# A change to a kernel

A Trainium2 kernel in raw Bass. Each change is traced through the code before it is run; then its result is given, and at the end why.

## The inputs

From the reference program:

~~~python
D_MODEL = 1024
BATCH = 1
SEQ = 512
DEPTH = 2
NSA_HEADS = 8
NSA_GROUPS = 2
NSA_HPG = NSA_HEADS // NSA_GROUPS
NSA_DK = 64
NSA_DV = 64
CMP_BLOCK = 32
CMP_STRIDE = 16
SLC_BLOCK = 64
N_SELECT = 16
WINDOW = 512
MLA_HEADS = 8
MLA_NOPE = 64
MLA_ROPE = 32
MLA_V = 64
MLA_Q_RANK = 384
MLA_KV_RANK = 256
ROPE_THETA = 10000.0
D_FF = 2816
N_MOD = 9
Q_BLOCK = 128
NORM_EPS = 1e-6
IN_SPLITS = (
    NSA_HEADS * NSA_DK,
    NSA_GROUPS * NSA_DK,
    NSA_GROUPS * NSA_DV,
    NSA_GROUPS * NSA_DK,
    NSA_GROUPS * NSA_DV,
    NSA_GROUPS * NSA_DK,
    NSA_GROUPS * NSA_DV,
    3 * NSA_HEADS,
    MLA_Q_RANK,
    MLA_KV_RANK,
    MLA_ROPE,
    2 * D_MODEL,
)
IN_TOTAL = sum(IN_SPLITS)
DEPTH_2 = 1
N_BRANCH = 4
BRANCH_WIDTH = 512
ML_HEADS = 4
ML_DK = 128
ML_DV = 128
FX_HEADS = 4
FX_DH = 128
LRU_WIDTH = 512
LRU_BLOCKS = 8
LRU_BLOCK = 64
CONV_WIDTH = 4
LRU_C = 8.0
GLA_HEADS = 4
GLA_DK = 64
GLA_DV = 128
GLA_RANK = 16
GLA_TAU = 16.0
D_FF_2 = 4 * D_MODEL
CHUNK = 64
def setup_inputs(seed=0):
    out = dict(first_inputs(seed))
    for name, value in second_inputs(seed + 1).items():
        if name != "x":
            out[name + "_2"] = value
    return out
def setup_inputs(seed=0):
    import zlib
    import numpy as np
    out = dict(_drawn_inputs(seed))
    spreads = {}
    factors = {'mla_q_norm': 8.0, 'mla_kv_norm': 3.878, 'fx_qnorm_g_2': 2.933, 'fx_knorm_g_2': 2.751}
    for name, (base, spread) in spreads.items():
        noise = np.random.default_rng([zlib.crc32(name.encode()), seed]).standard_normal(out[name].shape)
        drawn = base * np.exp(spread * noise) if base else spread * noise
        out[name] = __import__('jax').numpy.asarray(drawn.astype(out[name].dtype))
    for name, factor in factors.items():
        out[name] = (out[name] * factor).astype(out[name].dtype)
    return out
~~~

## The kernel

This version passes the check below. Parts that the changes do not touch are left out, as marked.

~~~python
S = 512
DM = 1024
FF1 = 22
FF2 = 32
NRAW = 5
NW = 3
AHEAD = 2
CHUNK_FF = 11
def chunks(n, step):
    return [(a, min(step, n - a)) for a in range(0, n, step)]
def plan():
    t, side = [], []
    def fm(name, nk, c):
        for k0, n in chunks(nk, 8):
            t.append((name, k0, n, c * 128, 128, True))
            if side:
                t.append(side.pop(0))
    def pair(n0, c0, n1, c1):
        t.append((n0, 0, 8, c0 * 128, 128, True))
        t.append((n1, 0, 8, c1 * 128, 128, True))
# ... lines 21 to 29 stand in the diff
                else:
                    fm(g, 8, j)
                    if u:
                        fm(u, 8, j)
            for m in range(8):
                for k0, nk in chunks(n, 8):
                    t.append((d, a + k0, nk, m * 128, 128, True))
                    if side:
                        t.append(side.pop(0))
        t.extend(side)
# ... lines 40 to 47 stand in the diff
        ffn(f"g1{l}", f"u1{l}", f"d1{l}", FF1, l == 0)
        pair(f"inA{l}", 0, f"inA{l}", 1)
        for c in range(2, 8):
            fm(f"inA{l}", 8, c)
        for c in range(4):
            for x in "kv":
                t.append((f"c1{x}{l}", 0, 1, c * 1024, 1024, False))
# ... lines 55 to 125 left out
        self.sem, self.n, self.at, self.counted = sem, 0, {}, False
    def up(self, *keys, frees=None):
        self.n += 1
        for k in keys + ((("free", frees),) if frees else ()):
            if self.counted:
                assert self.at[k] >= self.n, k
            else:
                self.at[k] = self.n
        return self.sem, 1
# ... lines 135 to 137 left out
    def now(self):
        return self.sem, self.n
# ... lines 140 to 144 left out
    def wait_ge(self, sem, n):
        if self.seen.get(sem.name, 0) < n:
            self.seen[sem.name] = n
            if self.eng is not None:
                self.eng.wait_ge(sem, n)
# ... lines 150 to 158 left out
    def get(self, name, k0, c0):
        t = self.todo[self.i]
        assert (t[0], t[1], t[3]) == (name, k0, c0), (t, name, k0, c0)
        self.i += 1
        return self.i - 1
# ... lines 164 to 188 left out
def program(nc, A, OUT):
# ... lines 190 to 192 left out
    ALU, ACT, AX = mybir.AluOpType, mybir.ActivationFunctionType, mybir.AxisListType
    MUL, ADD, SUB, MAX, MIN = ALU.mult, ALU.add, ALU.subtract, ALU.max, ALU.min
    todo = plan()
    cols, ncol = columns()
    slot, before, split = {}, {}, [i for i, t in enumerate(todo) if t[5]]
    for j, i in enumerate(split):
        slot[i], before[i] = j % NW, split[j - NW] if j >= NW else None
# ... lines 200 to 203 left out
    def sb(ctx, name, shape, dt=F32):
        return ctx.enter_context(nc.sbuf_tensor(f"s_{name}", shape, dt))
    ps = [top.enter_context(nc.psum_tensor(f"ps{i}", [128, 512], F32)) for i in range(8)]
    cst = sb(top, "cst", [128, ncol])
    x = sb(top, "x", [128, 8, 512])
    raw = [sb(top, f"raw{i}", [128, 1024]) for i in range(NRAW)]
    wh = [sb(top, f"wh{i}", [128, 1024], F32R) for i in range(NW)]
    wl = [sb(top, f"wl{i}", [128, 1024], F32R) for i in range(NW)]
    uh = sb(top, "uh", [128, 8, 512], F32R)
    ul = sb(top, "ul", [128, 8, 512], F32R)
    acc = sb(top, "acc", [128, 512])
    tmp = [sb(top, f"tmp{i}", [128, 512]) for i in range(4)]
    mod = sb(top, "mod", [128, 144])
    small = sb(top, "small", [128, 96])
    with ExitStack() as c:
        fh = sb(c, "fh", [128, CHUNK_FF, 512], F32R)
        fl = sb(c, "fl", [128, CHUNK_FF, 512], F32R)
# ... lines 221 to 226 stand in the diff
            vt = sb(c1, "vt", [128, 4, 256])
            gt = sb(c1, "gt", [128, 4, 24])
            pcT = sb(c1, "pcT", [128, 4, 2, 128])
            vc = sb(c1, "vc", [128, 4, 128])
            kc = sb(c1, "kc", [128, 64])
            dist = sb(c1, "dist", [128, 512])
# ... lines 233 to 290 left out
    ident, ones = col("ident", 0, 128), col("ones", 0, 128)
    kv = [[mq[:, 2 * i + j, :] for j in range(2)] for i in range(2)]
    hv, hk = mq[0:64, 7, 0:128], mq[:, 7, 128:160]
    hrep, sm = (mq[:, 7, a:a + n].rearrange("p (a b) -> p a b", b=32) for a, n in ((160, 128), (288, 96)))
    bcmp, pc, p5 = (mk[:, 2 * i:2 * i + 2, :].rearrange("p a b -> p (a b)") for i in range(3))
    ckv, rope = oB[:, 0:2, :], oB[:, 2:4, :]
    cq, acc2 = mq[:, 4:7, :], mk[:, 7, :]
    v31 = lambda ap: ap.rearrange("p (h n) -> p h n", n=32)[:, :, 0:31]
# ... lines 299 to 304 stand in the diff
        return wh[slot[i]][:, k * w:(k + 1) * w]
    def w_lo(i, k):
        w = todo[i][4]
        return wl[slot[i]][:, k * w:(k + 1) * w]
    def sem(name):
        return top.enter_context(nc.semaphore(name))
    s_raw = [sem(f"raw_landed{i}") for i in range(NRAW)]
    s_const, s_out = sem("constants_landed"), sem("out_written")
    tables_at = {}
# ... lines 314 to 320 stand in the diff
        return s_table, 16 * tables_at.get(name, 0)
    bank_of = {}
    def bank(g):
        return ps[bank_of[g]]
    stages = [("f10", "g10", "u10", "d10", FF1), ("f20", "g20", "u20", "d20", FF1), ("f11", "g11", "u11", "d11", FF1),
# ... lines 326 to 330 left out
    def tensor_engine(pe, TE):
        tiles = Tiles(todo)
        ring = [list(range(8)), 0]
        in_bank, gate_now = {}, {}
        def take(g, b=None):
            if b is None:
                b = ring[0][ring[1] % len(ring[0])]
                ring[1] += 1
            last = in_bank.get(b)
            in_bank[b] = g
            bank_of[g] = b
            if last is not None:
                for s in (s_act, s_dve):
                    if ("free", last) in s.at:
                        pe.wait_ge(*s["free", last])
            return ps[b]
        def get(name, k0, c0):
            i = tiles.get(name, k0, c0)
            if todo[i][5]:
                pe.wait_ge(*s_lo["lo", i])
            else:
                pe.wait_ge(*landed(i))
            return i
# ... lines 354 to 361 left out
        def fm(g, name, nk, c, h, l, key, k0=0, r0=0):
            o = take(g)
            for a, n in chunks(nk, 8):
                i = get(name, k0 + a, c * 128)
                for j in range(n):
                    k = a + j
                    pe.wait_ge(*s_dve[(*key, r0 + k)])
# ... lines 369 to 376 stand in the diff
                a = three(o0[:, :], i0, k, uh[:, k, :], ul[:, k, :], k == 0, k == 7)
                b = three(o1[:, :], i1, k, uh[:, k, :], ul[:, k, :], k == 0, k == 7)
            a.then_inc(*s_pe.up(("w", i0), ("ps", g0)))
            b.then_inc(*s_pe.up(("w", i1), ("ps", g1)))
        def tm(g, name, nk, w, per, h, l, key):
            os = [take((g, b)) for b in range(4)]
            for k0, n in chunks(nk, per):
                i = get(name, k0, 0)
                for b in range(4):
                    o = os[b][:, 0:w]
                    for j in range(n):
# ... lines 388 to 391 left out
                        ins = TE.matmul(o, h[:, k, sl(b)], w_lo(i, j), start=False, stop=k == nk - 1)
                    done = [("ps", (g, b))] if k0 + n == nk else []
                    if b == 3 or done:
                        ins.then_inc(*s_pe.up(*done, *([("w", i)] if b == 3 else [])))
        def sums(o, at, ap):
            for b in range(4):
                ins = TE.matmul(o[:, at + b:at + b + 1], ap[:, sl(b)], ones[:, 0:1], start=True, stop=True)
            return ins
        def row(g, dg):
            o = take(g)
            for b in range(4):
                pe.wait_ge(*s_dve["diag", g, b])
                ins = TE.matmul(o[:, sl(b)], ones, dg[:, sl(b)], start=True, stop=True)
            ins.then_inc(*s_pe.up(("ps", g)))
        def norm(st, parts, dg):
            for j, (ap, wait) in enumerate(parts):
                o = take(("ms", st, j))
# ... lines 409 to 421 stand in the diff
                            fm(("u", st, jj), u, 8, jj, uh, ul, ("u", st))
                for m in range(8):
                    fm(("d", st, a0, m), d, n, m, fh, fl, ("h", st), a0, a0)
            while tiles.side:
                side()
            s_pe.mark(("end", st))
        def tail(st):
            return [(acc, s_pool["sq", st]), (tmp[1], s_act["tail", st])]
        def scores(g, b, q, k, L):
            o = take(("S", g), b)
            TE.matmul(o[:, 0:L], q, k, start=True, stop=True).then_inc(*s_pe.up(("ps", ("S", g))))
        def turn(g, b, p, L):
            o = take(("T", g), b)
            pe.wait_ge(*s_dve["p", g])
            for j in range(L // 128):
                ins = TE.transpose(o[:, sl(j)], p[:, sl(j)], ident)
            ins.then_inc(*s_pe.up(("ps", ("T", g))))
        def mix(l):
            st = f"m{l}"
            pe.wait_ge(*CONST)
# ... lines 442 to 449 left out
            for j8 in range(4):
                t = [get(f"c1{n}{l}", 0, j8 * 1024) for n in "kv"]
                for jj in range(8):
                    j = 8 * j8 + jj
                    for i in range(2):
                        pe.wait_ge(*s_dve["kv", st, i])
                        src = kv[i][j // 16].rearrange("p (n s) -> p n s", s=16)[:, j // 16:j // 16 + 31, j % 16]
                        ins = TE.matmul(o[32 * i:32 * i + 31, 0:128], src, raw[t[i] % NRAW][:, sl(jj)], start=j == 0, stop=j == 31)
                ins.then_inc(*s_pe.up(("raw", t[0]), ("raw", t[1]), *([("ps", ("c1", st))] if j8 == 3 else [])))
# ... lines 459 to 463 left out
            TE.transpose(o[:, 0:64], hv, ident[0:64, 0:64]).then_inc(*s_pe.up(("ps", ("hT", st))))
# ... lines 465 to 469 left out
            TE.matmul(o[:, 128:256], mq[:, 7, 160:288], raw[i % NRAW][:, 128:256], start=True, stop=True).then_inc(*s_pe.up(("raw", i), ("ps", ("c2", st))))
# ... lines 471 to 473 left out
            for i in range(4):
                o = take(("cs", st, i))
                for hh in range(4):
                    ins = TE.matmul(o[:, 64 * hh:64 * hh + 64], oA[:, hh, sl(i)], kc[:], start=True, stop=True)
# ... lines 478 to 490 left out
            for i in range(4):
                o = take(("pT", st, i))
                pe.wait_ge(*s_pool["p5", st])
                for g in range(2):
                    ins = TE.transpose(o[:, sl(g)], p5[:, 256 * i + 128 * g:256 * i + 128 * g + 128], ident)
# ... lines 496 to 508 left out
            for t in range(len(units) + 6):
# ... lines 510 to 523 left out
                if 0 <= t - 6 < len(units):
                    n = t - 6
                    kind, h, i, br, g = units[n]
                    pair = ("o", st, kind, h if kind == "nsa" else h // 2)
# ... lines 528 to 533 left out
                    for j in range(i + 1):
                        v = vt[:, j, 128 * br + 64 * g:128 * br + 64 * g + 64] if kind == "nsa" else mv[:, j, 64 * h:64 * h + 64]
                        ins = TE.matmul(o, v, mT[n % 3][:, sl(j)], start=kind == "mla" and j == 0, stop=j == i and (kind == "mla" or br == 1))
# ... lines 537 to 547 left out
        def gate(c, b):
# ... lines 549 to 554 left out
            ins = three(o[:, :], i, 2 * k + 1, uh[:, 2 * k + 1, :], ul[:, 2 * k + 1, :], False, k == 3)
# ... lines 556 to 563 left out
        def head_norm(br, sq, c):
            fill(c, 4)
            o = take(("hs", br))
            for h in range(4):
                pe.wait_ge(*s_pool["hsq", br, h])
                ins = sums(o, 4 * h, sq[:, h, :])
# ... lines 570 to 581 left out
        def second():
# ... lines 583 to 591 left out
            for j in range(4):
                ins = TE.transpose(o[:, 4 * j:4 * j + 4], lai[:, sl(j)], ident[0:4, 0:4])
# ... lines 594 to 623 left out
            for i in range(8):
                pe.wait_ge(*s_pool["xsq", i])
                ins = sums(o, 4 * i, xsq[:, i, :])
# ... lines 627 to 636 left out
            for j in range(4):
                ins = TE.transpose(o[:, 4 * j:4 * j + 4], ffx[32:36, sl(j)], ident[32:36, 32:36])
# ... lines 639 to 645 left out
            for t in range(16 + 6):
# ... lines 647 to 651 left out
                if 0 <= t - 6 < 16:
# ... lines 653 to 657 left out
                    for j in range(i + 1):
                        ins = TE.matmul(bank(("xo", h))[:, sl(i)], xv[:, j, sl(h)], xT[n % 3][:, sl(j)], start=j == 0, stop=j == i)
# ... lines 660 to 683 left out
            for j in range(2):
                o = take(("la", j))
                TE.matmul(o[:], raw[i % NRAW][96:112, sl(j)], rows[96:112, :], start=True, stop=True).then_inc(
# ... lines 687 to 692 left out
            for i in range(2):
                o = take(("kT", i))
                pe.wait_ge(*s_dve["kd", i])
                for j in range(4):
                    ins = TE.transpose(o[:, sl(j)], ghs[:, 2 + i, sl(j)], ident)
                ins.then_inc(*s_pe.up(("ps", ("kT", i))))
            fill(c)
            pe.wait_ge(*s_dve["gv"])
            for i in range(2):
                pe.wait_ge(*s_act["kdT", i])
                os = [take(("ds", i, p)) for p in range(2)]
                for n in range(7):
                    p0 = 64 * (n % 2)
                    for g in range(2):
                        h = 2 * i + g
                        ins = TE.matmul(os[n % 2][64 * g:64 * g + 64, sl(n // 2)], gE[p0:p0 + 64, i, 128 * (n // 2) + 64 * g:128 * (n // 2) + 64 * g + 64],
                                        gv[p0:p0 + 64, n // 2, sl(h)], start=True, stop=True)
                ins.then_inc(*s_pe.up(("ps", ("ds", i))))
                fill(c)
            for h in range(4):
# ... lines 713 to 715 left out
                for j in range(4):
                    ins = TE.matmul(o[:, sl(j)], gqk[p0:p0 + 64, 2 + i, sl(j)], gqk[p0:p0 + 64, i, sl(j)], start=True, stop=True)
                ins.then_inc(*s_pe.up(("ps", ("gS", h))))
# ... lines 719 to 722 left out
                for j in range(4):
                    TE.matmul(o[:, sl(j)], gv[:, j, sl(h)], tmp[h][:, sl(j)], start=True, stop=False)
                    for n in (2 * j, 2 * j + 1):
                        ins = TE.matmul(o[:, 64 * n:64 * n + 64], gst[p0:p0 + 64, i, n, :], gqk[p0:p0 + 64, i, 64 * n:64 * n + 64],
                                        start=False, stop=n == 2 * j + 1)
                ins.then_inc(*s_pe.up(("ps", ("go", h))))
            head_norm(3, gqk, c)
            s_pe.mark(("end", "gl"))
            merge(3, c)
            for m in range(8):
# ... lines 733 to 749 stand in the diff
            ffn(f"f2{l}")
        o = take(("fs", 0))
        pe.wait_ge(*s_pool["sq", "s"])
        sums(o, 0, acc)
        pe.wait_ge(*s_pool["sq fin"])
        sums(o, 4, more).then_inc(*s_pe.up(("ps", ("fs", 0))))
        o = take(("fs", 1))
        pe.wait_ge(*s_act["tail", "s"])
        sums(o, 0, tmp[1]).then_inc(*s_pe.up(("ps", ("fs", 1))))
        o = take(("fs", 2))
        pe.wait_ge(*s_act["tail fin"])
# ... lines 761 to 766 left out
    def scalar_engine(act, SC):
        tiles = Tiles(todo)
        rounded = [0]
        def get(name, k0, c0, ahead=AHEAD):
            i = tiles.get(name, k0, c0)
            while rounded[0] <= min(i + ahead, len(todo) - 1):
                t = rounded[0]
                rounded[0] += 1
                if todo[t][5]:
                    n = todo[t][2] * todo[t][4]
                    act.wait_ge(*landed(t))
                    if before[t] is not None:
                        act.wait_ge(*s_pe["w", before[t]])
                    SC.activation(wh[slot[t]][:, 0:n], raw[t % NRAW][:, 0:n], ACT.Copy).then_inc(*s_hi.up(("hi", t)))
            return i
# ... lines 782 to 792 left out
        def fm_pair(n0, c0, n1, c1):
            get(n0, 0, c0 * 128)
            get(n1, 0, c1 * 128, 1)
# ... lines 796 to 798 left out
        def copy(g, dst, src, key, scale=1.0):
            act.wait_ge(*s_pe["ps", g])
            SC.activation(dst, src, ACT.Copy, scale=scale).then_inc(*s_act.up(key, frees=g))
        def apply(st, n, dst, scale, shift=None, before_k=None):
            for k in range(n):
                if before_k:
                    before_k(k)
                t0 = tmp[k % 4]
                act.wait_ge(*s_dve["ap", st, k])
                SC.activation(t0[:], t0[:], ACT.Identity, bias=0.0 if shift is None else shift(k), scale=scale(k)).then_inc(*s_act.up(("af", st, k)))
                act.wait_ge(*s_act.now())
                SC.activation(dst[:, k, :], t0[:], ACT.Copy).then_inc(*s_act.up(("uh", st, k)))
        def square(st, m, dst):
            act.wait_ge(*s_dve["x", st, m])
            act.wait_ge(*s_pool["sq", st, 5])
            SC.activation(dst[:], x[:, m, :], ACT.Square).then_inc(*s_act.up(("tail", st)))
        def norm(st):
            q = MOD[st]
            apply(st, 8, uh, lambda k: mod[:, q + 8 + k:q + 9 + k], lambda k: mod[:, q + k:q + k + 1])
        def ffn(st, after, first=False):
            _, g, u, d, nf = stages[st]
            tiles.side = list(ADA.get(st, []))
            for a0, n in chunks(nf, CHUNK_FF):
# ... lines 822 to 837 stand in the diff
                        act.wait_ge(*s_pe["ps", ("d", st, a0 - CHUNK_FF, 7)])
                    SC.activation(fh[:, j, :], s[:], ACT.Copy).then_inc(*s_act.up(("hh", st, jj)))
                for m in range(8):
                    fm(d, n, m, a0, st)
                    if a0 + n == nf and st == "f21":
                        act.wait_ge(*s_dve["x", after, m])
                        if m == 0:
                            SC.activation(more[:], x[:, 0, :], ACT.Square, scale=col("fin")).then_inc(*s_act.up(("fin", 0)))
                        elif m < 7:
                            if m > 2:
                                act.wait_ge(*s_pool["fin", m - 2])
                            SC.activation(tmp[2 + m % 2][:], x[:, m, :], ACT.Square, scale=col("fin", m)).then_inc(*s_act.up(("fin", m)))
            if after:
                square(after, 7, tmp[1])
            if st == "f21":
                act.wait_ge(*s_pool["fin", 5])
                SC.activation(tmp[3][:], x[:, 7, :], ACT.Square, scale=col("fin", 7)).then_inc(*s_act.up("tail fin"))
            while tiles.side:
                side(st)
            s_act.mark(("end", st))
            act.wait_ge(*s_pe["end", st])
            act.wait_ge(*s_dve["end", st])
            act.wait_ge(*s_pool["end", st])
# ... lines 861 to 871 left out
        def mix(l):
# ... lines 873 to 887 left out
            act.wait_ge(*s_pe["ps", ("c1", st)])
# ... lines 889 to 961 left out
        def feature(g, name, i, dst, bias, key, func=ACT.Identity, scale=1.0):
# ... lines 963 to 1024 left out
        def second():
# ... lines 1026 to 1161 left out
            for h in range(4):
                fill(c)
                copy(("go", h), ghs[:, h, :], bank(("go", h))[:], ("ghs", h))
            head_norm(3, ghs, c)
            barrier("gl")
            merge(3, c)
            for m in range(8):
# ... lines 1169 to 1194 stand in the diff
                norm("f11")
            ffn(f"f1{l}", f"m{l}", l == 0)
            norm(f"m{l}")
            mix(l)
            norm(f"f2{l}")
            ffn(f"f2{l}", "f11" if l == 0 else "s")
# ... lines 1201 to 1206 left out
    def vector_engine(dve, V):
        tiles = Tiles(todo)
        rest = [0]
        def get(name, k0, c0, ahead=AHEAD):
            i = tiles.get(name, k0, c0)
            while rest[0] <= min(i + ahead, len(todo) - 1):
                t = rest[0]
                rest[0] += 1
                if todo[t][5]:
                    n, w = todo[t][2] * todo[t][4], slot[t]
                    dve.wait_ge(*s_hi["hi", t])
                    V.tensor_tensor(wl[w][:, 0:n], raw[t % NRAW][:, 0:n], wh[w][:, 0:n].bitcast(F32), SUB).then_inc(*s_lo.up(("lo", t)))
            return i
        def ada(st, l, g, k, ahead=AHEAD):
            i = get(f"ada{l}", 8 * g + k, 0, ahead)
            o = 72 * l + 8 * g + k
            v, op = (1.0, ADD) if g % 3 == 1 else (0.5, MUL) if g in (2, 8) else (0.0, ADD)
            dve.wait_ge(*landed(i))
            dve.wait_ge(*s_act["crow", st])
            V.tensor_tensor_reduce(raw[i % NRAW][:], raw[i % NRAW][:], crow[:], 1.0, 0.0, MUL, ADD, mod[:, o:o + 1]).then_inc(*s_dve.up(("raw", i)))
            dve.wait_ge(*s_dve.now())
            dve.wait_ge(*CONST)
            V.tensor_scalar(mod[:, o:o + 1], mod[:, o:o + 1], col(f"bada{l}", 8 * g + k), v, ADD, op).then_inc(*s_dve.up(("mod", l, g, k)))
# ... lines 1230 to 1237 left out
        def fm_pair(n0, c0, n1, c1):
            get(n0, 0, c0 * 128)
            get(n1, 0, c1 * 128, 1)
# ... lines 1241 to 1243 left out
        def low(dst, src, hi, wait, key):
            dve.wait_ge(*wait)
            V.tensor_tensor(dst, src, hi.bitcast(F32), SUB).then_inc(*s_dve.up(key))
        def diag(g, dg, at):
            for b in range(4):
                V.tensor_scalar(dg[:, sl(b)], ident, small[:, at + b:at + b + 1], None, MUL).then_inc(*s_dve.up(("diag", g, b)))
        def mean(g, at, n, div, eps, key):
            dve.wait_ge(*s_pe["ps", g])
            V.tensor_scalar(small[:, at:at + n], bank(g)[:, at:at + n], 1.0 / div, eps, MUL, ADD).then_inc(*s_dve.up(key, frees=g))
        def more_mean(g, at, div, key):
            dve.wait_ge(*s_pe["ps", g])
            dve.wait_ge(*s_dve.now())
            V.scalar_tensor_tensor(small[:, at:at + 4], bank(g)[:, 0:4], 1.0 / div, small[:, at:at + 4], MUL, ADD).then_inc(*s_dve.up(key, frees=g))
        def norm(st, parts, dg):
            mean(("ms", st, 0), 0, 4, DM, 1e-6, ("mean", st))
            for j in range(1, parts):
# ... lines 1260 to 1274 stand in the diff
            if gate is None:
                V.tensor_tensor(x[:, m, :], bank(g)[:], x[:, m, :], ADD).then_inc(*s_dve.up(key, frees=g))
            else:
                V.scalar_tensor_tensor(x[:, m, :], bank(g)[:], gate, x[:, m, :], MUL, ADD).then_inc(*s_dve.up(key, frees=g))
        def ffn(st, after, first=False):
            _, g, u, d, nf = stages[st]
            tiles.side = list(ADA.get(st, []))
            for a0, n in chunks(nf, CHUNK_FF):
# ... lines 1283 to 1295 stand in the diff
                        V.tensor_tensor(s[:], s[:], bank(("u", st, jj))[:], MUL).then_inc(*s_dve.up(("prod", st, jj), frees=("u", st, jj)))
                    else:
                        dve.wait_ge(*s_act["gate", st, jj])
                        V.tensor_tensor(s[:], s[:], s[:], MUL).then_inc(*s_dve.up(("prod", st, jj)))
                    low(fl[:, j, :], s[:], fh[:, j, :], s_act["hh", st, jj], ("h", st, jj))
                for m in range(8):
                    fm(d, n, m, a0, st)
                    gate = mod[:, MOD[st] + 16 + m:MOD[st] + 17 + m] if st in MOD else None
                    update(("d", st, a0, m), m, gate, ("x", after if a0 + n == nf else (st, a0), m))
            while tiles.side:
                side(st)
            s_dve.mark(("end", st))
            dve.wait_ge(*s_pe["end", st])
            dve.wait_ge(*s_act["end", st])
            dve.wait_ge(*s_pool["end", st])
# ... lines 1311 to 1315 left out
            V.tensor_tensor_reduce(P[n % 4][:, 0:L], bank(("S", (st, n)))[:, 0:L], bias, 1.0, 3.0e38, ADD, MIN, few(F, n, 0)).then_inc(
                *s_dve.up(("s", (st, n)), frees=("S", (st, n))))
# ... lines 1318 to 1555 left out
        def second():
# ... lines 1557 to 1660 left out
            for i in range(4):
                fm("zlru", 8, i)
                src = rR[:, i % 2, :]
# ... lines 1664 to 1741 left out
            for i in range(2):
                dve.wait_ge(*s_pe["ps", ("ds", i)])
                dve.wait_ge(*s_act["gdec", i])
                for n in range(7):
                    dve.wait_ge(*s_dve.now())
                    V.scalar_tensor_tensor(gst[:, i, n + 1, :], gst[:, i, n, :], gdec[:, i, n:n + 1],
                                           bank(("ds", i, n % 2))[:, sl(n // 2)], MUL, ADD).then_inc(
# ... lines 1749 to 1756 left out
            head_norm(3, ghs, "glg", ggg, c)
            barrier("gl")
            merge(3, c)
            for m in range(8):
                fm("wo2", 8, m)
# ... lines 1762 to 1781 stand in the diff
            mix(l)
            norm(f"f2{l}", 2, tmp[2])
            apply(f"f2{l}", ("u", f"f2{l}"), x, 8, ("r", f"f2{l}"), uh, ul)
            ffn(f"f2{l}", "f11" if l == 0 else "s")
        mean(("fs", 0), 0, 4, DM, 1e-6, ("mean", "fin", 0))
        V.tensor_scalar(small[:, 4:8], bank(("fs", 0))[:, 4:8], 1.0 / DM, 0.0, MUL, ADD).then_inc(*s_dve.up(("mean", "fin", 1), frees=("fs", 0)))
        more_mean(("fs", 1), 0, DM, ("mean", "s"))
        more_mean(("fs", 2), 4, DM, ("mean", "fin", 2))
        dve.wait_ge(*s_pool["rstd", "s"])
        V.tensor_tensor(small[:, 4:8], small[:, 4:8], small[:, 32:36], MUL).then_inc(*s_dve.up(("fin", 0)))
        dve.wait_ge(*s_dve.now())
        V.tensor_tensor(small[:, 4:8], small[:, 4:8], small[:, 32:36], MUL).then_inc(*s_dve.up(("fin", 1)))
        dve.wait_ge(*s_dve.now())
        V.tensor_scalar(small[:, 4:8], small[:, 4:8], 1e-6, None, ADD).then_inc(*s_dve.up(("fin", 2)))
        V.tensor_tensor(small[:, 64:72], col("fin", 0, 8), col("n1", 0, 8), MUL).then_inc(*s_dve.up("fn"))
        diag(("r1",), tmp[2], 32)
        dve.wait_ge(*s_pool["rstd", "fin"])
        V.tensor_tensor(small[:, 36:40], small[:, 36:40], small[:, 32:36], MUL).then_inc(*s_dve.up(("fin", 3)))
# ... lines 1800 to 1806 left out
    def pool_engine(pool, PO):
        def rstd(key, wait, at, n):
            pool.wait_ge(*wait)
            half = col("half", 0, 4)
            for j in range(n // 4):
                a = at + 4 * j
                PO.tensor_tensor(small[:, 32 + a:36 + a], small[:, a:a + 4], half, ALU.pow).then_inc(*s_pool.up(("rstd", key)))
        def squares(st, fin=False):
            for m in range(7):
                pool.wait_ge(*s_dve["x", st, m])
                if m == 0:
                    PO.tensor_tensor(acc[:], x[:, 0, :], x[:, 0, :], MUL).then_inc(*s_pool.up(("sq", st, 0)))
                    continue
                t = tmp[m % 2]
                PO.tensor_tensor(t[:], x[:, m, :], x[:, m, :], MUL).then_inc(*s_pool.up(("sq1", st, m)))
                pool.wait_ge(*s_pool.now())
                PO.tensor_tensor(acc[:], acc[:], t[:], ADD).then_inc(*s_pool.up(("sq", st, m), ("sq", st)))
                if fin:
                    pool.wait_ge(*s_act["fin", m])
                    PO.tensor_tensor(more[:], more[:], tmp[2 + m % 2][:], ADD).then_inc(*s_pool.up(("fin", m), "sq fin"))
# ... lines 1827 to 1831 left out
        def mix(l):
# ... lines 1833 to 1839 left out
            for i in range(3):
# ... lines 1841 to 1847 left out
                PO.tensor_tensor(acc[:], acc[:], t[:], ADD).then_inc(*s_pool.up(("cq", st, i)))
            for i, t in ((3, acc2), (4, tmp[3][:])):
                pool.wait_ge(*s_act["dn", st, i])
                PO.tensor_tensor(t, ckv[:, i - 3, :], ckv[:, i - 3, :], MUL).then_inc(*s_pool.up(("ckv", st, i)))
# ... lines 1852 to 1855 left out
            for g in range(2):
                for i in range(4):
                    PO.tensor_copy(p5v[:, i, g, :, :], pc.rearrange("p (i h g n) -> p i h g n", i=4, h=4, g=2)[:, i, :, g, :]).then_inc(*s_pool.up(("p5", st)))
            n = 0
            pool.wait_ge(*s_pe["ps", ("pT", st, 3)])
            for h in range(8):
                t0, t1 = tmp[2 * (n % 2)], tmp[2 * (n % 2) + 1]
                if h % 4 < 3:
                    pool.wait_ge(*s_dve["turn", st, n])
                    PO.tensor_tensor(mq[64:96, h, :], t0[64:96, :], t1[64:96, :], ADD).then_inc(*s_pool.up(("turned", st, n), ("mq", st)))
# ... lines 1866 to 1873 left out
        def head_norm(br, hs, wait):
            for h in range(4):
                pool.wait_ge(*wait(h))
                PO.tensor_tensor((lqk[:, 4:8, :] if br == 0 else gqk)[:, h, :], hs[:, h, :], hs[:, h, :], MUL).then_inc(*s_pool.up(("hsq", br, h)))
            rstd(("h", br), s_dve["mean", "h", br], 0, 16)
        def second():
            pool.wait_ge(*s_act["rowcopy"])
            for k in range(8):
                pool.wait_ge(*s_act["fx", k])
                PO.tensor_tensor(x[:, k, :], x[:, k, :], acc[:], MUL).then_inc(*s_pool.up(("fx", k)))
# ... lines 1884 to 1890 left out
            for i in range(8):
                pool.wait_ge(*s_act["xqk", i])
                PO.tensor_tensor(xsq[:, i, :], xqk[:, i, :], xqk[:, i, :], MUL).then_inc(*s_pool.up(("xsq", i)))
            rstd("x", s_dve["mean", "x"], 0, 32)
            barrier("fx")
            barrier("lr")
            head_norm(3, ghs, lambda h: s_act["ghs", 3])
# ... lines 1898 to 1907 stand in the diff
                rstd("f11", s_dve["mean", "f11"], 0, 4)
            squares(f"m{l}")
            barrier(f"f1{l}")
            rstd(f"m{l}", s_dve["mean", f"m{l}"], 0, 4)
            mix(l)
            rstd(f"f2{l}", s_dve["mean", f"f2{l}"], 0, 4)
# ... lines 1914 to 1920 left out
    def sync_engine(sp, SY):
        at = [0, 0]
        def tab(name, dst, src):
            tables_at.setdefault(name, len(tables_at) + 1)
            SY.dma_start(dst, src).then_inc(s_table, 16)
        def upto(name, more=7):
            while at[0] < min(starts[name] + more if name else len(todo), len(todo)):
                i = at[0]
                name_, k0, nk, c0, w, parts = todo[i]
                n, off, last = nk * w, at[1], i - NRAW
                if last >= 0:
                    reader = s_lo["lo", last] if todo[last][5] else {"ad": s_dve, "lr": s_act}.get(todo[last][0][:2], s_pe)["raw", last]
                    sp.wait_ge(*reader)
                SY.dma_start(raw[i % NRAW][:, 0:n], A["w"][off:off + 128 * n].rearrange("(p n) -> p n", p=128)).then_inc(s_raw[i % NRAW], 16)
                at[0], at[1] = i + 1, off + 128 * n
        def after(*sections):
# ... lines 1937 to 1945 stand in the diff
            after(f"f1{l}")
            tab(f"dist {st}", dist[:], A["dist"])
            tab(f"bcmp {st}", bcmp, A["bcmp"])
            upto(f"inB{l}")
            tab(f"rope {st}", rope, A["rope"].rearrange("p (a n) -> p a n", a=2))
# ... lines 1951 to 1971 left out
        for m in range(8):
            sp.wait_ge(*s_dve["x", None, m])
            SY.dma_start(OUT[128 * m:128 * m + 128, :], x[:, m, :]).then_inc(s_out, 16)
        sp.wait_ge(s_out, 128)
    signals = (s_hi, s_lo, s_pe, s_act, s_dve, s_pool)
    for engine in (tensor_engine, scalar_engine, vector_engine, pool_engine, sync_engine):
# ... lines 1978 to 2022 left out
def arrange(x):
# ... lines 2024 to 2026 left out
    M = {}
    def diag(blocks):
        n = len(blocks)
        a, b = blocks[0].shape
        out = np.zeros((n * a, n * b), f)
        for i, m in enumerate(blocks):
            out[i * a:i * a + a, i * b:i * b + b] = m
        return out
    heads = [h for i in range(4) for h in (i, 4 + i)]
    perm = np.concatenate([np.arange(64 * h, 64 * h + 64) for h in heads])
    swap = np.concatenate([np.arange(16, 32), np.arange(16)])
    for l in range(2):
        w = x["w_in"][l]
# ... lines 2040 to 2045 stand in the diff
        M[f"inT{l}"] = np.concatenate([vs, vw, gn], 1)
        for n in "kv":
            w1 = x[f"cmp{n}_w1"][l].reshape(32, 64, 64)
            M[f"c1{n}{l}"] = np.concatenate([diag([w1[j], w1[j]]) for j in range(32)], 1)
        M[f"c2{l}"] = np.concatenate([diag([x[f"cmp{n}_w2"][l]] * 2) for n in "kv"], 1)
        M[f"inB{l}"] = np.concatenate([cq, ckv, np.zeros((1024, 64), f), kr, kr[:, swap]], 1)
# ... lines 2052 to 2073 left out
        M[n] = cat(pieces, g)
# ... lines 2075 to 2084 left out
    for name, k0, nk, c0, w, _ in todo:
# ... lines 2086 to 2089 left out
    cst = np.zeros((128, ncol), f)
# ... lines 2091 to 2120 left out
def kernel(**inputs):
# ... lines 2122 to 2127 left out
    A = {n: nc.dram_tensor(n, a.shape, mybir.dt.float32, kind="ExternalInput").ap() for n, a in arrays.items()}
# ... lines 2129 to 2132 left out
~~~

## The check

Each version is built for the chip and then run in the instruction-level simulator with its race detector on. The run must end, and the outputs must be finite and agree with the reference within bounds. A version can fail by a data race, a semaphore race, a deadlock, NaN or inf, wrong values, a read of memory that it has not written, or a refusal by the build. The simulator fills memory that was never written with NaN and refuses most reads of bytes that still belong to an earlier tile.

## Change 1, to the kernel above

~~~diff
--- before.py
+++ after.py
@@ -21,9 +21,10 @@
     def ffn(g, u, d, nf, ahead=False):
         for a, n in chunks(nf, CHUNK_FF):
             for j in range(a, a + n):
+                if ahead and j < 4:
+                    continue
                 if j == 0 and u:
-                    if not ahead:
-                        pair(g, 0, u, 0)
+                    pair(g, 0, u, 0)
                 elif j < 2 and not u:
                     if j == 0:
                         pair(g, 0, g, 1)
@@ -40,8 +41,9 @@
         side.clear()
     def ada(l, groups):
         side.extend((f"ada{l}", 8 * g + k, 1, 0, 1024, False) for g in groups for k in range(8))
-    pair("g10", 0, "u10", 0)
-    t.extend(("ada0", 8 * g + k, 1, 0, 1024, False) for k in range(8) for g in (1, 0))
+    for k in range(8):
+        t.extend(("ada0", 8 * g + k, 1, 0, 1024, False) for g in (1, 0))
+        t.append(("gu10", k, 1, 0, 1024, True))
     for l in range(2):
         if l == 0:
             ada(0, range(2, 9))
@@ -221,6 +223,8 @@
         crow = sb(c, "crow", [128, 1024])
         more = sb(c, "more", [128, 512])
     with ExitStack() as c:
+        fsq = sb(c, "fsq", [128, 8, 512])
+    with ExitStack() as c:
         oA, oB = sb(c, "oA", [128, 4, 512]), sb(c, "oB", [128, 4, 512])
         with ExitStack() as c1:
             kk = sb(c1, "kk", [128, 2, 2, 512])
@@ -299,6 +303,7 @@
     SLOPE = [2.0 ** -(h + 1) for h in range(8)]
     b64 = lambda ap: ap.rearrange("p (n s) -> p n s", s=64)
     sl = lambda b: slice(128 * b, 128 * b + 128)
+    uf = lambda k: fsq[:, k, :]
     few = lambda t, u, j: t[:, 4 * (u % 6) + j:4 * (u % 6) + j + 1]
     def w_hi(i, k):
         w = todo[i][4]
@@ -314,7 +319,9 @@
     s_table = sem("table_landed")
     s_hi, s_lo = Signal(sem("weights_hi")), Signal(sem("weights_lo"))
     s_pe, s_act, s_dve, s_pool = (Signal(sem(n)) for n in ("pe_done", "act_done", "dve_done", "pool_done"))
-    CONST = (s_const, 32)
+    s_x = [sem("x_landed0"), sem("x_landed1")]
+    s_x_at = lambda k: (s_x[k // 4], 16)
+    CONST = (s_const, 16)
     def landed(i):
         return s_raw[i % NRAW], 16 * (i // NRAW + 1)
     def table(name):
@@ -369,8 +376,8 @@
                     ins = three(o[:, :], i, j, h[:, k, :], l[:, k, :], k == 0, k == nk - 1)
                 ins.then_inc(*s_pe.up(("w", i), ("ps", g)))
                 side()
-        def fm_pair(g0, n0, c0, g1, n1, c1, key, tiles2=None):
-            i0, i1 = tiles2 or (get(n0, 0, c0 * 128), get(n1, 0, c1 * 128))
+        def fm_pair(g0, n0, c0, g1, n1, c1, key):
+            i0, i1 = get(n0, 0, c0 * 128), get(n1, 0, c1 * 128)
             o0, o1 = take(g0), take(g1)
             for k in range(8):
                 pe.wait_ge(*s_dve[(*key, k)])
@@ -409,13 +416,33 @@
                 pe.wait_ge(*wait)
                 sums(o, 0, ap).then_inc(*s_pe.up(("ps", ("ms", st, j))))
             row(("r", st), dg)
-        def ffn(st, first=None):
+        def ffn(st, first=False):
             _, g, u, d, nf = stages[st]
             tiles.side = list(ADA.get(st, []))
+            if first:
+                four = [(x_, st, j) for j in range(4) for x_ in "gu"]
+                os = []
+                for k in range(8):
+                    for g_ in (1, 0):
+                        tiles.get("ada0", 8 * g_ + k, 0)
+                    i = get("gu10", k, 0)
+                    pe.wait_ge(*s_dve["u", st, k])
+                    for n, f in enumerate(four):
+                        c = 4 * (n % 2) + n // 2
+                        if k == 0:
+                            os.append(take(f))
+                        h, lo = wh[slot[i]][:, sl(c)], wl[slot[i]][:, sl(c)]
+                        TE.matmul(os[n][:], h, uh[:, k, :], start=k == 0, stop=False)
+                        TE.matmul(os[n][:], lo, uh[:, k, :], start=False, stop=False)
+                        ins = TE.matmul(os[n][:], h, ul[:, k, :], start=False, stop=k == 7)
+                        if n == 7 or k == 7:
+                            ins.then_inc(*s_pe.up(*([("w", i)] if n == 7 else []), *([("ps", f)] if k == 7 else [])))
             for a0, n in chunks(nf, CHUNK_FF):
                 for jj in range(a0, a0 + n):
+                    if first and jj < 4:
+                        continue
                     if jj == 0:
-                        fm_pair(("g", st, 0), g, 0, ("u", st, 0) if u else ("g", st, 1), u or g, 0 if u else 1, ("u", st), first)
+                        fm_pair(("g", st, 0), g, 0, ("u", st, 0) if u else ("g", st, 1), u or g, 0 if u else 1, ("u", st))
                     elif u or jj > 1:
                         fm(("g", st, jj), g, 8, jj, uh, ul, ("u", st))
                         if u:
@@ -733,17 +760,18 @@
                 fm(("wo", "s", m), "wo2", 8, m, uh, ul, ("mu",))
             s_pe.mark(("end", "s"))
             ring[:] = [list(range(8)), 0]
-        first = get("g10", 0, 0), get("u10", 0, 0)
+        pe.wait_ge(*CONST)
+        o = take(("ms", "f10", 0))
         for k in range(8):
-            for g in (1, 0):
-                tiles.get("ada0", 8 * g + k, 0)
-        pe.wait_ge(*CONST)
-        norm("f10", [(tmp[2], s_act["tail", "f10", 7]), (tmp[1], s_act["tail", "f10", 6]), (tmp[0], s_act["tail", "f10", 5]),
-                     (acc, s_pool["sq", "f10"])], tmp[3])
+            pe.wait_ge(*(s_dve if k % 2 else s_act)["sq0", k])
+            for b in range(4):
+                ins = TE.matmul(o[:, 4 * k + b:4 * k + b + 1], uf(k)[:, sl(b)], ones[:, 0:1], start=True, stop=True)
+        ins.then_inc(*s_pe.up(("ps", ("ms", "f10", 0))))
+        row(("r", "f10"), tmp[3])
         for l in range(2):
             if l:
                 norm("f11", tail("f11"), tmp[2])
-            ffn(f"f1{l}", None if l else first)
+            ffn(f"f1{l}", l == 0)
             norm(f"m{l}", tail(f"m{l}"), tmp[2])
             mix(l)
             norm(f"f2{l}", tail(f"f2{l}"), tmp[2])
@@ -822,16 +850,15 @@
                 for j in range(n):
                     jj = a0 + j
                     s = tmp[jj % 4]
-                    if jj == 0:
-                        if not first:
-                            fm_pair(g, 0, u or g, 0 if u else 1)
-                    elif u or jj > 1:
+                    if jj == 0 and not first:
+                        fm_pair(g, 0, u or g, 0 if u else 1)
+                    elif (u or jj > 1) and not (first and jj < 4):
                         fm(g, 8, jj, 0, st)
                     act.wait_ge(*s_pe["ps", ("g", st, jj)])
                     if jj > 3:
                         act.wait_ge(*s_dve["h", st, jj - 4])
                     SC.activation(s[:], bank(("g", st, jj))[:], ACT.Silu if u else ACT.Relu).then_inc(*s_act.up(("gate", st, jj), frees=("g", st, jj)))
-                    if u and jj:
+                    if u and jj and not (first and jj < 4):
                         fm(u, 8, jj, 0, st)
                     act.wait_ge(*s_dve["prod", st, jj])
                     if a0:
@@ -1169,26 +1196,19 @@
                 fm("wo2", 8, m)
             square("up", 7, tmp[1])
             barrier("s")
-        get("g10", 0, 0)
-        get("u10", 0, 0)
+        for k in range(0, 8, 2):
+            act.wait_ge(*s_x_at(k))
+            SC.activation(uf(k), x[:, k, :], ACT.Square).then_inc(*s_act.up(("sq0", k)))
         act.wait_ge(*table("crow f10"))
         SC.activation(crow[:], crow[:], ACT.Silu).then_inc(*s_act.up(("crow", "f10")))
-        act.wait_ge(*CONST)
-        SC.activation(acc[:], x[:, 0, :], ACT.Square).then_inc(*s_act.up(("sq0", 0)))
-        for k in range(1, 8):
-            if k > 4:
-                act.wait_ge(*s_pool["sq0", k - 4])
-            SC.activation(tmp[(k - 1) % 4][:], x[:, k, :], ACT.Square).then_inc(*s_act.up(("sq0", k), ("tail", "f10", k)))
-        for k in range(7):
-            get("ada0", 8 + k, 0)
-            get("ada0", k, 0)
         q0 = MOD["f10"]
         def rest(k):
-            if k == 7:
-                get("ada0", 15, 0)
-                get("ada0", 7, 0, 1)
+            for g in (1, 0):
+                get("ada0", 8 * g + k, 0, 0)
+            get("gu10", k, 0, 0 if k < 7 else AHEAD)
             act.wait_ge(*s_dve["mod", 0, 1, k])
             act.wait_ge(*s_dve["mod", 0, 0, k])
+        copy(("r", "f10"), more[:], bank(("r", "f10"))[:], ("row", "f10"))
         apply("f10", 8, uh, lambda k: mod[:, q0 + 8 + k:q0 + 9 + k], lambda k: mod[:, q0 + k:q0 + k + 1], rest)
         for l in range(2):
             if l:
@@ -1260,15 +1280,22 @@
                 more_mean(("ms", st, j), 0, DM, ("mean", st))
             dve.wait_ge(*s_pool["rstd", st])
             diag(("r", st), dg, 32)
-        def apply(st, key, src, n, g, dst_h, dst_l, before_k=None):
+        def apply(st, key, src, n, g, dst_h, dst_l, before_k=None, after_k=None):
             for k in range(n + 1):
                 if k < n:
                     if before_k:
                         before_k(k)
                     dve.wait_ge(*s_pe["ps", g])
-                    V.tensor_tensor(tmp[k % 4][:], src[:, k, :], bank(g)[:], MUL).then_inc(
-                        *s_dve.up(("ap", st, k), frees=g if k == n - 1 else None))
-                if k > 0:
+                    if after_k and k:
+                        dve.wait_ge(*s_act["row", st])
+                    V.tensor_tensor(tmp[k % 4][:], src[:, k, :], more[:] if after_k and k else bank(g)[:], MUL).then_inc(
+                        *s_dve.up(("ap", st, k), frees=g if k == (0 if after_k else n - 1) else None))
+                    if after_k:
+                        after_k(k)
+                        low(dst_l[:, k, :], tmp[k % 4][:], dst_h[:, k, :], s_act["uh", st, k], (*key, k))
+                elif after_k:
+                    continue
+                if k > 0 and not after_k:
                     low(dst_l[:, k - 1, :], tmp[(k - 1) % 4][:], dst_h[:, k - 1, :], s_act["uh", st, k - 1], (*key, k - 1))
         def update(g, m, gate, key):
             dve.wait_ge(*s_pe["ps", g])
@@ -1283,13 +1310,12 @@
                 for j in range(n):
                     jj = a0 + j
                     s = tmp[jj % 4]
-                    if jj == 0:
-                        if not first:
-                            fm_pair(g, 0, u or g, 0 if u else 1)
-                    elif u or jj > 1:
+                    if jj == 0 and not first:
+                        fm_pair(g, 0, u or g, 0 if u else 1)
+                    elif (u or jj > 1) and not (first and jj < 4):
                         fm(g, 8, jj, 0, st)
                     if u:
-                        if jj:
+                        if jj and not (first and jj < 4):
                             fm(u, 8, jj, 0, st)
                         dve.wait_ge(*s_pe["ps", ("u", st, jj)])
                         dve.wait_ge(*s_act["gate", st, jj])
@@ -1762,20 +1788,27 @@
                 dve.wait_ge(*s_pool["fx", m])
                 update(("wo", "s", m), m, None, ("x", "up", m))
             barrier("s")
-        get("g10", 0, 0)
-        get("u10", 0, 0)
-        for k in range(7):
-            ada("f10", 0, 1, k)
-            ada("f10", 0, 0, k)
-        norm("f10", 4, tmp[3])
+        for k in range(1, 8, 2):
+            dve.wait_ge(*s_x_at(k))
+            V.tensor_tensor(uf(k), x[:, k, :], x[:, k, :], MUL).then_inc(*s_dve.up(("sq0", k)))
+        dve.wait_ge(*s_pe["ps", ("ms", "f10", 0)])
+        V.reduce_sum(small[:, 0:4], bank(("ms", "f10", 0))[:, 0:32].rearrange("p (k b) -> p b k", b=4), AX.X).then_inc(
+            *s_dve.up(("sum", "f10"), frees=("ms", "f10", 0)))
+        dve.wait_ge(*s_dve.now())
+        V.tensor_scalar(small[:, 0:4], small[:, 0:4], 1.0 / DM, 1e-6, MUL, ADD).then_inc(*s_dve.up(("mean", "f10")))
+        ada("f10", 0, 1, 0, 0)
+        dve.wait_ge(*s_pool["rstd", "f10"])
+        diag(("r", "f10"), tmp[3], 32)
         def later(k):
-            if k == 7:
-                ada("f10", 0, 1, 7)
-                ada("f10", 0, 0, 7, 1)
+            if k:
+                ada("f10", 0, 1, k, 0)
+            ada("f10", 0, 0, k, 0)
+        def split(k):
+            get("gu10", k, 0, 0 if k < 7 else AHEAD)
         for l in range(2):
             if l:
                 norm("f11", 2, tmp[2])
-            apply(f"f1{l}", ("u", f"f1{l}"), x, 8, ("r", f"f1{l}"), uh, ul, None if l else later)
+            apply(f"f1{l}", ("u", f"f1{l}"), x, 8, ("r", f"f1{l}"), uh, ul, None if l else later, None if l else split)
             ffn(f"f1{l}", f"m{l}", l == 0)
             norm(f"m{l}", 2, tmp[2])
             apply(f"m{l}", ("u", f"m{l}"), x, 8, ("r", f"m{l}"), uh, ul)
@@ -1898,10 +1931,6 @@
             barrier("gl")
             squares("up")
             barrier("s")
-        for k in range(1, 5):
-            pool.wait_ge(*s_act["sq0", k])
-            PO.tensor_tensor(acc[:], acc[:], tmp[k - 1][:], ADD).then_inc(*s_pool.up(("sq0", k), ("sq", "f10")))
-            pool.wait_ge(*s_pool.now())
         rstd("f10", s_dve["mean", "f10"], 0, 4)
         for l in range(2):
             if l:
@@ -1937,9 +1966,10 @@
             for s in (s_pe, s_act, s_dve, s_pool):
                 for k in sections:
                     sp.wait_ge(*s["end", k])
+        SY.dma_start(x[:, 0:4, :], A["x"][0:512, :].rearrange("(k p) s -> p k s", p=128)).then_inc(s_x[0], 16)
+        SY.dma_start(x[:, 4:8, :], A["x"][512:1024, :].rearrange("(k p) s -> p k s", p=128)).then_inc(s_x[1], 16)
+        SY.dma_start(cst[:], A["cst"]).then_inc(s_const, 16)
         tab("crow f10", crow[:], A["crow"])
-        SY.dma_start(cst[:], A["cst"]).then_inc(s_const, 16)
-        SY.dma_start(x[:], A["x"].rearrange("(k p) s -> p k s", p=128)).then_inc(s_const, 16)
         for l in range(2):
             st = f"m{l}"
             upto(f"inA{l}")
@@ -2040,6 +2070,8 @@
         M[f"ada{l}"] = x["w_ada"][l].T
         for i in "12":
             M[f"g{i}{l}"], M[f"u{i}{l}"], M[f"d{i}{l}"] = (x[f"ffn{i}_{n}"][l] for n in ("gate", "up", "down"))
+        if l == 0:
+            M["gu10"] = np.concatenate([M["g10"][:, :512], M["u10"][:, :512]], 1)
         kc, vc, ks, vs, kw, vw = (w[:, 512 + 128 * i:640 + 128 * i] for i in range(6))
         gn, cq, ckv, kr, gm = (w[:, a:b] for a, b in ((1280, 1304), (1304, 1688), (1688, 1944), (1944, 1976), (1976, 4024)))
         M[f"inA{l}"] = np.concatenate([w[:, perm], kc, vc, ks, kw], 1)
~~~

### Trace

1. The diff in order.
 - `plan`: `ffn(ahead)` skips j<4. The head of the list becomes, for each k, ada0 8+k, ada0 k, `gu10` k.
 - `fsq` [128,8,512] gets its own ExitStack. `uf` is added.
 - `s_x` has two semaphores. `CONST` drops to 16.
 - PE: `fm_pair` loses `tiles2`. The `first` block runs k-outer over eight banks. The f10 sums are one bank of 32 columns.
 - ACT and DVE: `first` skips jj<4. Squares are split by parity. ACT copies the row to `more`. DVE `apply` gains `after_k`.
 - Pool: its f10 additions are gone.
 - SP: x comes in two DMAs, before `cst`.
 - `arrange`: `M["gu10"]`.

2. Tile list. Entries are 3k, 3k+1 and 3k+2 for k=0..7, so gu k=0 is tile 2 and gu k=7 is tile 23. Then j=4 gives tile 24 = g10, 25 = a side ada, 26 = u10.
 PE takes ada 8+k, ada k, gu k. ACT's `rest` takes the same with g in (1, 0). DVE takes ada(1,0) early, then `later(0)` takes ada(0,0) and `split(0)` takes gu. For k=7 it takes 21, 22, 23. All three then skip jj<4 with no `get` and no side call, and resume at jj=4. The asserted names and k0 agree: `("gu10", k, 0)` against (name, k, c0=0).

3. Memory. `fsq` follows a closed stack, so it starts where `fh` starts. It is 16384 bytes against 22528 for `fh`, so it does not reach `fl`, `crow` or `more`. Can ACT write `fh` while PE still reads `uf`? ACT writes `fh` after `s_pe["ps", ("g", st, 0)]`, a later PE count than the sums' increment, and the Trainium skill's TensorE page says matmuls complete in program order. DVE's writes of odd slices were waited for by PE through `("sq0", k)`. It closes.

4. x and constants. ACT waits at k=0,2,4,6 and DVE at 1,3,5,7, so each meets both semaphores at 16 before `apply` reads all of x. Pool's first x read comes after `s_dve["x", ...]`.
 With ACT's CONST wait and Pool's `sq0` waits removed, who covers `half` in `rstd`? Pool waits for the mean, the mean follows `("ps", ("ms", "f10", 0))`, and PE issued that after `pe.wait_ge(*CONST)`. DVE's `ident` in `diag` follows `ada("f10", 0, 1, 0, 0)`, which waits CONST itself. Closed for both.

5. Sums. Columns 4k+b, k=0..7, b=0..3, are each written by a start/stop matmul. `first_mm` clears bits and not data, so earlier columns survive. `reduce_sum` views `[:, 0:32]` as p b k and reduces k, giving four block sums. The scale is 1/1024 plus 1e-6. `s_dve.now()` separates the two DVE instructions that share `small`. One PSUM input is legal for VectorE.

6. Row and `more`. `diag` writes tmp[3], PE writes bank 1, then ACT copies it to `more` while DVE's k=0 multiply reads the same bank. Both wait only for PE's `ps`, so nothing orders these two reads. Is that a fault? They are reads and no bytes change, so as a data race there is none. The Trainium skill's PSUM page counts two different engines reading one bank and quadrant together as a collision on silicon. DVE first waits for tile 1 and runs a 1024-wide reduction, which may separate them, but no wait guarantees it. This stays open as a possible bank conflict.
 For k≥1 DVE waits `s_act["row", st]`, so `more` is written before it is read.

7. Bank reuse. Takes go ms→0, r→1, then the eight accumulators →2,3,4,5,6,7,0,1. Bank 0 waits for `sum` on DVE. Bank 1 waits for both `("free", r)` entries: ACT's copy and DVE's k=0, where `frees` is set with `after_k`. Later multiplies use `more`. The next take, ("g", f10, 4), is bank 2, freed by ACT's gate 0. Each accumulator has its own bank, so its start at k=0 clears no other group.

8. Progress through the rings.
 - k=0: ACT copies the row, rounds tile 2 into slot 0, and waits for mod, both of which DVE issued before its multiply. DVE then waits `hi 2`, writes `lo 2`, waits `uh 0`, writes ul 0. PE can run k=0.
 - k=3: gu is tile 11, slot 0. ACT waits `s_pe["w", 2]`, which needs u 0 and lo 2, both already issued. Tile 7's load waits `lo 2`, tile 5's waits DVE's raw 0.
 - k=7: AHEAD=2 makes ACT round 23 and 24. Tile 24 is split number 8, slot 2, so it waits for PE on gu5, which needs u 5 and lo 17. Its load waits for raw 19, ada k=6 on DVE, done. DVE's `split(7)` waits hi 23 and 24, both issued by ACT before it waits for mod 7, which DVE computed in `later(7)`. No cycle is found.

9. tmp reuse. DVE's multiply k=3 overwrites tmp[3] after `ps r`, so PE has read the diagonal. Multiply k+4 follows low k, which waited `uh k`, so ACT is finished with that buffer. In `ffn`, ACT writes tmp[0] after `ps g0`, which follows u 7. Ordered.

10. Arithmetic. `four` alternates g and u. c = 4*(n%2)+n//2 gives g j→j and u j→4+j, matching `M["gu10"]` = 512 gate columns and then 512 up columns. The products are hi·uh, lo·uh and hi·ul over k=0..7, with start only at k=0 and stop only at k=7. `w` fires at n=7 for each k, `ps` for each group at k=7. The hidden part of `arrange` may alter entries of M after the concatenation; printed lines show none for g10, and `apply` already carries scale and shift from `mod`.

11. The non-first paths keep their meaning. With `after_k` None, `frees` is at n-1 and low is delayed by one. Removing `("sq", "f10")` and `("tail", "f10", k)` leaves no printed reader.

12. Weighing. Tile order, weight slots, raw loads and accumulator banks all close. The riskiest write is ACT's `fh` over `fsq`, closed by the wait on `("ps", ("g", st, jj))`. The residual doubt is the read against read on bank 1, which counts only if the detector treats paired reads as a bank conflict. The forecast is a pass.

Verdict before the run: it passes the check (chance of passing: 77 in 100).

### Result

The version failed with a data race.

~~~text
PsumBankConflict: PSUM bank conflict (core 0): Activation READ(ps1) and the earlier DVE READ(ps1) both use PSUM bank 1, partitions 0-31, and nothing orders them: the earlier instruction is DVE instruction #17 and engine Activation is only synchronized with DVE instructions through #13.
Prior Instruction I-18692 : DVE TensorTensor wait:S[pe_done]>=2 out=[dt.float32@s_tmp0_set:[[512, 128], [1, 512]]] in=[dt.float32@s_x_set:[[4096, 128], [1, 512]], dt.float32@ps1_set:[[512, 128], [1, 512]]] op=AluOpType.mult  update:S[dve_done]++1
Current Instruction I-24816 : ACT Activation wait:S[pe_done]>=2 out=[dt.float32@s_more_set:[[512, 128], [1, 512]]] in=[dt.float32@ps1_set:[[512, 128], [1, 512]], 0, 1, 0] func=ActivationFunctionType.Copy  update:S[act_done]++1
~~~

## Trying a fix

Step 6 already found this fault. The message's DVE TensorTensor is `apply`'s k=0 multiply and its Activation is the copy into `more`; both read `ps1` after only `pe_done` >= 2. DVE must wait for `s_act["row", st]` at k=0 too, which keeps the copy and the split schedule.

~~~diff
--- before.py
+++ after.py
@@ -1287,5 +1287,5 @@
                         before_k(k)
                     dve.wait_ge(*s_pe["ps", g])
-                    if after_k and k:
+                    if after_k:
                         dve.wait_ge(*s_act["row", st])
                     V.tensor_tensor(tmp[k % 4][:], src[:, k, :], more[:] if after_k and k else bank(g)[:], MUL).then_inc(
~~~

DVE's bank read now follows the completed ACT copy, so the two reads of bank 1 are ordered. The copy waits only for PE's row, which needs `diag`, issued by DVE earlier, and it precedes ACT's first `rest`; no cycle arises. Counts, `frees` and space stay the same. The f10 accumulators use separate banks with their own readers, and no second unordered bank pair is seen. The remaining risk is a later fault that this early stop hid. Chance of passing: 87 in 100.

The patched version passed the check.

The run confirms that the wait at k=0 closes the conflict and that no second fault follows; the patched version was not run on a chip. This is a cure: ACT's completed copy now precedes DVE's read of the bank, and nothing else gains a wait. Given up is any overlap of that copy with the k=0 multiply. With this wait in place, k=0 could also read `more[:]`, which no run tested.

## Why change 1 failed

The deciding rule, in the check's report and in the Trainium skill's PSUM page alike, is that two engines may not use one bank and quadrant unordered, reads against reads included. A shared wait on TensorE's `ps` orders each reader after the write, not one reader against the other. Before the change, DVE alone read the row's bank.

A chip is exposed too. The page measured ScalarE-read with VectorE-read raising `PSUM_COLLISION`, with colliding readers mostly getting wrong data. Whether these two reads overlap in time on silicon is not run.

The trace in hindsight. Step 6 found the exact pair: "nothing orders these two reads". It then denied a data race because "no bytes change" and left the pair open as a possible bank conflict, although the PSUM page's rule counts reads against reads. It added that DVE's reduction "may separate them", and rightly that no wait guarantees it; duration is not an order. Step 12 reduced this to a "residual doubt" and forecast a pass. Its claim that the doubt "counts only if the detector treats paired reads as a bank conflict" is false, because the page's rule is about the chip. The printed `copy`, with its sole wait on `s_pe["ps", g]`, beside `bank(g)[:]` for k=0 in `apply`, was enough.

Step 6 is right that tile 1's reduction comes first on DVE: `later(0)` issues it before the multiply. ACT's copy stands before `apply` and so before any `rest` wait on `mod`. Step 8 says DVE had issued the mod work "before its multiply", which is right. The copy has no wait on `mod` and does not need `later(0)`; it follows only the first `ada`, which stands before `diag` in DVE's queue. Step 8's search for a cycle also holds with the patch: the copy needs only PE's row, whose `diag` DVE has already issued.

Step 3 says "DVE's writes of odd slices were waited for by PE"; the code confirms it with `s_dve if k % 2 else s_act`.

To carry over. When a change adds a second engine's read of a PSUM bank and quadrant that another engine also reads, look for an order, direct or through other engines, from one reader's completion to the other; a common wait on the TensorE producer does not order them, and reads against reads count.
